# A change to a kernel

A Trainium2 kernel in Tile. Each change is traced through the code before it is run; then its result is given, and at the end why.

## The inputs

From the reference program:

~~~python
D_MODEL = 1024
BATCH = 1
SEQ = 256
DEPTH = 4
N_MIXERS = 3
D_INNER = D_MODEL
PLE_DIM = 256
CONV_WIDTH = 3
SSM_GROUP = 16
SSM_STATE = 64
SSM_GROUPS = D_INNER // SSM_GROUP
DT_MIN = 1e-3
DT_MAX = 1e-1
RWKV_HEAD = 64
RWKV_HEADS = D_INNER // RWKV_HEAD
DECAY_LORA = 64
ICLR_LORA = 64
RWKV_GN_EPS = 64e-5
LN_EPS = 1e-5
DN_ALPHA = (2 * DEPTH) ** 0.25
DN_BETA = (8 * DEPTH) ** -0.25
N_CONV = (DEPTH + 2) // 3
N_SSM = (DEPTH + 1) // 3
N_RWKV = DEPTH // 3
DEPTH_2 = 2
GRID_W = 64
CTX_LEN = 256
HEAD_DIM = 64
Q_BLOCK = 128
EPS = 1e-6
ROPE_THETA = 10000.0
D_FF = 2816
ADA_STD = 0.02
N_MOD = 9
A_HEADS = 8
A_KV_HEADS = 2
B_HEADS = 8
B_NOPE = 64
B_ROPE = 32
B_VDIM = 64
B_KV_RANK = 256
B_QK = B_NOPE + B_ROPE
C_HEADS = 8
C_DK = 64
C_DV = 64
C_CHUNK = 64
D_HEADS = 8
D_WIN_H = 8
D_WIN_W = 16
N_EVEN = (DEPTH_2 + 1) // 2
N_ODD = DEPTH_2 // 2
A_QW = A_HEADS * HEAD_DIM
A_KVW = A_KV_HEADS * HEAD_DIM
B_QW = B_HEADS * B_QK
AB_IN = A_QW + 2 * A_KVW + B_QW + B_KV_RANK + B_ROPE
def setup_inputs(seed=0):
    out = dict(first_inputs(seed))
    for name, value in second_inputs(seed + 1).items():
        if name != "x":
            out[name + "_2"] = value
    return out
def setup_inputs(seed=0):
    import zlib
    import numpy as np
    out = dict(_drawn_inputs(seed))
    spreads = {}
    factors = {'ssm_lam_re': 64.0,
     'ssm_lam_im': 64.0,
     'ssm_log_dt': 64.0,
     'ssm_b_re': 64.0,
     'ssm_b_im': 64.0,
     'ssm_c_re': 64.0,
     'ssm_c_im': 64.0,
     'ssm_w_glu': 3.661,
     'ssm_b_glu': 8.0,
     'rwkv_w1': 8.0,
     'rwkv_w2': 8.0,
     'rwkv_a0': 8.0,
     'rwkv_a1': 8.0,
     'rwkv_a2': 8.0,
     'rwkv_k_k': 8.0,
     'rwkv_k_a': 8.0,
     'rwkv_lnx_g': 8.0,
     'rwkv_lnx_b': 8.0,
     'ab_a_qn_2': 8.0,
     'ab_a_kn_2': 8.0,
     'ab_b_qn_2': 8.0,
     'ab_b_kn_2': 8.0,
     'ab_b_kvn_2': 8.0,
     'hgrn_lb_2': 5.909,
     'cd_c_gn_2': 5.783,
     'cd_d_qn_2': 8.0,
     'cd_d_kn_2': 8.0,
     'cd_d_rpb_2': 23.068}
    for name, (base, spread) in spreads.items():
        noise = np.random.default_rng([zlib.crc32(name.encode()), seed]).standard_normal(out[name].shape)
        drawn = base * np.exp(spread * noise) if base else spread * noise
        out[name] = jnp.asarray(drawn.astype(out[name].dtype))
    for name, factor in factors.items():
        out[name] = (out[name] * factor).astype(out[name].dtype)
    return out
~~~

## The kernel

This version passes the check below. Parts that the changes do not touch are left out, as marked.

~~~python
import itertools
from contextlib import ExitStack
import numpy as np
import concourse.bass as bass
import concourse.tile as tile
from concourse import mybir
F32 = mybir.dt.float32
F32R = mybir.dt.float32r
BF16 = mybir.dt.bfloat16
U8 = mybir.dt.uint8
AF = mybir.ActivationFunctionType
ALU = mybir.AluOpType
AX = mybir.AxisListType
PSUM = bass.MemoryType.PSUM
D = 1024
S = 256
NCH = D // 128
ALPHA = 8 ** 0.25
MAGIC = 12582912.0
TWO_PI = 6.2831853
# ... lines 21 to 31 left out
def blocks(tl, mt=1):
    n, k, _ = tl.shape
    t = tl.reshape(n // mt, mt, k // 128, 128, 128)
    return np.ascontiguousarray(t.transpose(0, 3, 2, 1, 4)).reshape(n // mt, 128, -1)
def wblocks(w, cols=None, mt=1):
    cols = range(0, w.shape[1], 128) if cols is None else cols
    return blocks(tiles_of(w, cols), mt)
def wsplit(w):
    h = w.shape[0] // 2
    b = np.stack([wblocks(w[:h], mt=2), wblocks(w[h:], mt=2)], axis=1)
    return np.ascontiguousarray(b).reshape(-1, 128, b.shape[-1])
def fcols(v):
    v = np.asarray(v)
    return v.reshape(-1, v.shape[-1] // 128, 128).transpose(2, 0, 1).reshape(128, -1)
def tok(x):
    return np.ascontiguousarray(x.T.reshape(-1, 128, x.shape[0]).transpose(1, 0, 2))
class Cols:
    def __init__(self):
        self.at, self.parts, self.n = {}, [], 0
    def add(self, name, a):
        a = np.asarray(a, np.float32)
        self.at[name] = self.n
        self.parts.append(a)
        self.n += a.shape[1]
    def array(self):
        return np.ascontiguousarray(np.concatenate(self.parts, axis=1))
def constants():
    groups = {}
    c = groups["base"] = Cols()
    c.add("ident", np.eye(128))
# ... lines 62 to 67 stand in the diff
    c = groups["rwkv"] = Cols()
    s_, t_ = np.arange(64)[:, None], np.arange(64)[None, :]
    strict, incl = (s_ < t_) * 1.0, (s_ <= t_) * 1.0
    c.add("p1mask", np.block([[strict, incl], [strict, incl]]))
    two = lambda m: np.kron(np.eye(2), m)
    c.add("ltmask", two(strict.T))
    c.add("eye", np.tile(np.eye(64), (2, 1)))
    for lv in range(6):
        b = 1 << lv
        m = (s_ // (2 * b) == t_ // (2 * b)) & (s_ // b % 2 == 0) & (t_ // b % 2 == 1)
        c.add(f"lv{lv}", np.tile(m * 1.0, (2, 1)))
    c.add("lvT0", two(((s_ == t_ + 1) & (s_ % 2 == 1)) * 1.0))
    c = groups["rwkv"]
    c.add("restart", np.broadcast_to((np.arange(S) % 64 != 0) * 1.0, (128, S)))
    c = groups["second"] = Cols()
# ... lines 83 to 85 left out
    ca, sa, ra = rope_head(64)
    cb, sb, rb = rope_head(32)
    c.add("cos_a", np.tile(ca.T, (2, 1)))
    c.add("sin_a", np.tile(sa.T, (2, 1)))
    c.add("rot_a", np.kron(np.eye(2), ra))
    full = lambda v, fill: np.concatenate([np.full((64, S), fill), v.T, np.full((32, S), fill)])
    c.add("cos_b", full(cb, 1.0))
# ... lines 93 to 101 left out
def rope_head(dim):
# ... lines 103 to 110 left out
    cc, sc = one(t % 64, dim // 2)
# ... lines 112 to 117 left out
    return np.concatenate([cr, cc], -1), np.concatenate([sr, sc], -1), m
def pack(inp):
# ... lines 120 to 124 left out
    order = [q * D + m * 128 for m in range(NCH) for q in (1, 2, 3, 0)]
# ... lines 126 to 132 left out
    st = lambda v: np.asarray(v).reshape(32, 128).T
# ... lines 134 to 136 left out
    p.add("lam_re", st(a["ssm_lam_re"][0]))
    p.add("lam_im", st(a["ssm_lam_im"][0]))
    p.add("log_dt", st(np.repeat(a["ssm_log_dt"][0][:, None], 64, 1)))
    p.add("ssm_d", fcols(a["ssm_d"][0]))
    p.add("b_glu", fcols(a["ssm_b_glu"][0]))
    bc = np.zeros((4, 128, 32, 32), np.float32)
    for e in range(2):
        for q, n in enumerate(("ssm_b_re", "ssm_b_im")):
            bc[q, e * 64:e * 64 + 64, :, e * 16:e * 16 + 16] = a[n][0, e::2].transpose(1, 0, 2)
        for q, n in enumerate(("ssm_c_re", "ssm_c_im")):
# ... lines 147 to 152 left out
    w1 = np.zeros((D, 256), np.float32)
# ... lines 154 to 161 left out
    o["cond"] = np.concatenate([a["c_2"], a["c_ctx_2"].reshape(1, D)])
    p.add("ada_b", fcols(a["ada_b_2"]))
    F = 2816
    for l in range(2):
        w = a["ada_w_2"][l]
        o[f"ada{l}"] = np.ascontiguousarray(w.T).reshape(72, 128, D)
        for h in range(2):
            w1, w3 = (tiles_of(a[n][l, h], range(0, F, 128)) for n in ("ffn_w1_2", "ffn_w3_2"))
            o[f"ffn_in{l}{h}"] = blocks(np.stack([w1, w3], axis=1).reshape(44, D, 128))
            w2 = a["ffn_w2_2"][l, h]
            for j, (r0, r1) in enumerate(FFN_PARTS):
# ... lines 173 to 175 left out
    z = lambda n: np.zeros((D, n), np.float32)
# ... lines 177 to 185 left out
    two = lambda v: np.tile(np.asarray(v).reshape(-1, 1), (2, 1))
# ... lines 187 to 195 left out
    row, col = t // 64, t % 64
    left = np.clip(col - 8, 0, 48)
    dr = row[None, :] - row[:, None] + 7
    dc = col[None, :] - col[:, None] + 15
    inside = (col[None, :] >= left[:, None]) & (col[None, :] < left[:, None] + 16)
# ... lines 201 to 203 left out
    for n, v in (("rwkv_lnx_g", fcols(a["rwkv_lnx_g"][0])), ("ln_g", fcols(a["ln_g"])), ("norm_g", fcols(a["norm_g_2"])), ("a_qn", two(a["ab_a_qn_2"][0])), ("a_kn", two(a["ab_a_kn_2"][0])),
                 ("b_qn", pad(a["ab_b_qn_2"][0])), ("b_kn", pad(a["ab_b_kn_2"][0])), ("c_gn", two(a["cd_c_gn_2"][0])), ("d_qn", two(a["cd_d_qn_2"][0])), ("d_kn", two(a["cd_d_kn_2"][0])),
# ... lines 206 to 213 left out
TABLES = dict(exp=(AF.Exp, AF.Tanh), sig=(AF.Tanh, AF.Sigmoid), ln=(AF.Ln, AF.Exp), trig=(AF.Sin,), gelu=(AF.Gelu_apprx_tanh, AF.Tanh), silu=(AF.Silu, AF.Tanh, AF.Sin))
BANKS = dict(mm=3, st=1, ca=2, cb=2)
class Stream:
# ... lines 217 to 229 left out
    def wants_shared(self):
        return isinstance(self.req, tuple) and self.req[0] in self.shared
# ... lines 232 to 235 left out
    def step(self):
        if not isinstance(self.req, tuple):
# ... lines 238 to 240 left out
        if shared and key in self.cache:
            w = self.cache.pop(key)
        else:
# ... lines 244 to 246 left out
            elif shared and self.keeps():
# ... lines 248 to 251 left out
def free_size(ap):
    n = 1
    for d in ap.shape[1:]:
        n *= d
    return n
class Model:
    def __init__(self):
        self.writes, self.used, self.rings = {}, {}, {}
    def box(self, ap):
        (ps, pn), *free = ap.ap
        p, f = divmod(ap.offset, ps) if ps else (0, ap.offset)
        return p, p + pn, f, f + 1 + sum((n - 1) * abs(k) for k, n in free)
# ... lines 264 to 276 left out
    def free(self, key, bufs):
# ... lines 278 to 285 left out
class Engine:
# ... lines 287 to 289 left out
    def place(self, ready, dur):
        for i, (s, e) in enumerate(self.gaps):
            start = max(s, ready)
            if start + dur <= e:
                self.gaps[i:i + 1] = [g for g in ((s, start), (start + dur, e)) if g[1] > g[0] + 0.05]
                return start + dur
        start = max(self.t, ready)
        if start > self.t + 0.05:
            self.gaps.append((self.t, start))
        self.t = start + dur
        return self.t
    def any_time(self, dur):
        now = self.net.now()
        self.gaps = [g for g in self.gaps if g[1] > now - EARLY]
        self.place(now - EARLY, dur)
    def __getattr__(self, name):
        f, net = getattr(self.eng, name), self.net
        def call(*args, **kw):
# ... lines 308 to 312 left out
            end = self.place(max(m.ready(v, self) for v in ins + outs), self.fixed + free_size(outs[0]) / self.rate)
# ... lines 314 to 318 left out
            return f(**kw)
        return call
class TensorE:
    def __init__(self, net):
        self.net, self.t = net, net.nc.tensor
    def count(self, dur, out, ins):
        net = self.net
        m = net.model
        net.idle += max([0.0] + [m.ready(v, self) - net.now() for v in ins + [out]])
        net.cost += dur
# ... lines 329 to 340 stand in the diff
        self.t.matmul(out, lhsT=lhsT, rhs=rhs, start=start, stop=stop)
    def transpose(self, out, in_, ident):
        self.count(0.11, out, [in_])
        self.t.transpose(out, in_, ident)
class Net:
    def __init__(self, tc, ap, pat, cat, es):
        self.tc, self.nc, self.ap, self.pat, self.cat = tc, tc.nc, ap, pat, cat
        nc = self.nc
        self.cost = self.idle = 0.0
        self.T = TensorE(self)
        self.V, self.A = Engine(self, nc.vector, 0.07, 960.0, 0.25), Engine(self, nc.scalar, 0.1, 1200.0, 0.15)
        self.model, self.end = Model(), 0.0
        self.const = self.pool(es, "const", 1)
        self.cs = {}
        self.pr = self.const.tile([128, ap["params"].shape[1]], F32, name="pr")
# ... lines 356 to 359 left out
        for i, e in enumerate((1e-5, 1e-6, 64e-5, MAGIC, 1.5707963)):
# ... lines 361 to 369 left out
        self.junk = self.few.tile([128, D], BF16, name="junk")
        self.side, self.next = None, 0.0
        self.pre = None
        self.parts, self.stage = [0, 0], ""
        self.sums = {}
# ... lines 375 to 385 left out
    def ps(self, pool="mm"):
        return self.model.alloc(self.psum[pool].tile([128, 512], F32, name="ps_" + pool), pool, BANKS[pool])
    def slot(self, i, shape, name, dt=F32):
        return self.model.alloc(self.slots.tile([128, *shape], dt, name=name, tag=f"s{i}"), i, 1)
    def pair(self, i, j, name):
        return tuple(self.slot(k, [NCH, S], f"{name}_{q}", F32R) for k, q in ((i, "hi"), (j, "lo")))
    def tmp(self, tag, n=S):
        b = 2 if tag in ("td", "te") else 3
        return self.model.alloc(self.t1.tile([128, n], F32, name=tag, bufs=b), tag, b)
    def big(self, name):
        self.second = self.model.alloc(self.const.tile([128, 2304], F32, name=name, tag="second"), "second", 1)
        return self.second
# ... lines 398 to 401 left out
    def consts(self, group, tile_=None):
        src = self.ap["const_" + group]
        self.cs[group] = self.const.tile([128, src.shape[1]], F32, name="cs_" + group) if tile_ is None else tile_
        self.nc.sync.dma_start(out=self.cs[group], in_=src)
    def c(self, name, n=128, off=0):
        g, k = self.cat[name]
        return self.cs[g][:, k + off:k + off + n]
    def p(self, name, off=0, n=1):
        k = self.pat[name] + off
        return self.pr[:, k:k + n]
    def act(self, out, in_, func, **kw):
        if func == AF.Ln and self.acts != "ln":
            self.tc.keep_in_program_order(self.A.preload_act_table_set("natural_log_exp_and_others"))
            self.acts = "ln"
            i = self.A.activation(out=out, in_=in_, func=func, **kw)
            self.tc.keep_in_program_order(i)
            return i
        if func not in TABLES.get(self.acts, ()):
            self.acts = next((n for n, t in TABLES.items() if func in t), self.acts)
        return self.A.activation(out=out, in_=in_, func=func, **kw)
# ... lines 422 to 439 left out
    def par(self, gens, width, last=None, most=3):
        todo, live = iter(gens), []
        last = [last, 0.0, None] if last else None
        while True:
            while len(live) < width and (not live or self.chains < most):
                g = next(todo, None)
                if g is None:
                    break
                live.append([g, 0.0, None])
                self.chains += 1
            both = live + ([last] if last else [])
            if not both:
                return
            c = next((c for c in both if c[1] <= self.now()), None)
            if c is None:
                yield Until(max(min(c[1] for c in both), self.now() + 0.01))
                continue
            self.end = self.now()
            try:
                y = c[0].send(c[2])
            except StopIteration:
                if c is last:
                    last = None
                else:
                    live.remove(c)
                    self.chains -= 1
                continue
            c[2] = None
            if isinstance(y, tuple):
                c[2] = yield y
            else:
                c[1] = y if isinstance(y, Until) else self.end
    def get(self, req):
# ... lines 473 to 482 left out
        nc.scalar.activation(out=hi[:, :n], in_=w[:, :n], func=AF.Copy)
# ... lines 484 to 488 left out
    def split(self, x, hi, lo):
        self.A.activation(out=hi, in_=x, func=AF.Copy)
        self.V.tensor_tensor(out=lo, in0=x, in1=hi.bitcast(F32), op=ALU.subtract)
    def mm3(self, out, w, x, m=0, k0=0, start=True, stop=True):
        T = self.T
        if not isinstance(w, tuple):
            for k in range(w.shape[1]):
                T.matmul(out, lhsT=w[:, k, m * 128:(m + 1) * 128], rhs=x[:, k0 + k], start=start and k == 0, stop=stop and k == w.shape[1] - 1)
            return
        (wh, wl), (xh, xl) = w, x
        kc = wh.shape[1]
# ... lines 500 to 505 left out
    def mm3g(self, out, w, x, m=0):
        n = (w[0] if isinstance(w, tuple) else w).shape[1]
        f = lambda t, k: t[:, k:min(k + PIECE, n)]
        for k in range(0, n, PIECE):
            if k and self.fine:
                yield Until(self.now())
            part = tuple(f(t, k) for t in w) if isinstance(w, tuple) else f(w, k)
            self.mm3(out, part, x, m, k, k == 0, k + PIECE >= n)
    def mm3t(self, out, x, w, t0, k0=0, start=True, stop=True):
        T = self.T
        (wh, wl), (xh, xl) = w, x
        kc = wh.shape[1]
# ... lines 518 to 523 left out
        return self.slot(slots[0], [NCH, S], what) if name in RAW else self.pair(*slots, what)
    def put(self, dst, k, tmp, f):
        if isinstance(dst, tuple):
            f(tmp)
            self.split(tmp, dst[0][:, k], dst[1][:, k])
        else:
            f(dst[:, k])
    def linear(self, name, x, take, kc=8, mt=1, tiles=None):
        n = self.ap[name].shape[0]
# ... lines 533 to 540 left out
    def bsum(self, lhsT, src, nch, n=S):
        ps = self.ps(min(("st", "mm"), key=lambda n: max(self.model.free(n, BANKS[n]) + 0.1, self.now())))
# ... lines 543 to 545 left out
    def rsqrt(self, ms, eps, scale=1.0):
        V = self.V
        y, t = self.tmp("tc"), self.tmp("tc")
        self.act(y, ms, AF.Ln, bias=self.fixed[eps] if eps else 0.0, scale=scale)
        self.act(y, y, AF.Exp, scale=-0.5)
        self.A.activation(out=t, in_=y, func=AF.Square)
        V.scalar_tensor_tensor(out=t, in0=ms, scalar=eps / scale, in1=t, op0=ALU.add, op1=ALU.mult)
        V.scalar_tensor_tensor(out=y, in0=t, scalar=3.0 / scale, in1=y, op0=ALU.subtract, op1=ALU.mult)
# ... lines 554 to 562 left out
        self.A.activation(out=t[:, k], in_=x, func=AF.Square)
    def load_x(self):
        x = self.xp.tile([128, NCH, S], F32, name="x")
        hi, lo = self.pair(0, 1, "x0")
        for h in range(4):
            s = slice(2 * h, 2 * h + 2)
# ... lines 569 to 578 left out
    def conv(self, X, j):
# ... lines 580 to 582 left out
        st = {}
        def take(t, ps):
            m, q = divmod(t, 4)
            if q == 0:
                st["cg"] = self.tmp("ta")
                self.A.activation(out=st["cg"], in_=ps, func=AF.Copy)
            elif q == 1:
                u = self.tmp("tb", S + 2)
                nc.gpsimd.memset(u[:, 0:2], 0.0)
                self.V.tensor_tensor(out=u[:, 2:], in0=st["cg"], in1=ps, op=ALU.mult)
                c = st["c"] = self.tmp("ta")
                k = lambda i: self.p("conv_k", (j * 3 + i) * NCH + m)
                self.A.activation(out=c, in_=u[:, 0:S], func=AF.Copy, scale=k(0))
                self.V.scalar_tensor_tensor(out=c, in0=u[:, 1:S + 1], scalar=k(1), in1=c, op0=ALU.mult, op1=ALU.add)
                self.V.scalar_tensor_tensor(out=c, in0=u[:, 2:S + 2], scalar=k(2), in1=c, op0=ALU.mult, op1=ALU.add)
            elif q == 2:
                st["z"] = self.tmp("te")
                self.act(st["z"], ps, AF.Silu)
                self.V.tensor_tensor(out=st["c"], in0=st["c"], in1=st["z"], op=ALU.mult)
            else:
                c = st["c"]
# ... lines 604 to 617 left out
    def ple_proj(self, i):
# ... lines 619 to 622 left out
        for k in range(2):
            pf = t[:, 0, k] if raw else self.tmp("te")
# ... lines 625 to 627 left out
        yield from self.linear(f"ple_proj{i}", t[:, 0] if raw else (t[:, 0], t[:, 1]), lambda m, ps: self.A.activation(out=pp[:, m], in_=ps, func=AF.Copy), 2, 4)
        return pp
    def ple_norm(self, R, i, split=True, free=2):
# ... lines 631 to 633 left out
        total = self.slot(free, [S], "total")
        def take(m, ps):
            t = self.tmp("ta")
            self.act(t, ps, AF.Tanh, scale=0.5)
# ... lines 638 to 656 left out
        xs = self.pair(0, 1, "xs") if split else None
        for k in range(NCH):
            self.V.scalar_tensor_tensor(out=r[:, k], in0=r[:, k], scalar=self.p("ln_g", i * NCH + k), in1=rstd, op0=ALU.mult, op1=ALU.mult)
            self.A.activation(out=x[:, k], in_=r[:, k], func=AF.Identity, bias=self.p("ln_b", i * NCH + k))
            if split:
                self.split(x[:, k], xs[0][:, k], xs[1][:, k])
        self.hold -= 1
        yield 6.0
        return x, xs
    def ssm_prep(self):
# ... lines 667 to 673 stand in the diff
        small = lambda: (lambda k: t11[:, k:k + 32])(1024 + 32 * next(cnt))
        tt = lambda o, a, b, op: V.tensor_tensor(out=o, in0=a, in1=b, op=op)
        MUL, ADD, SUB = ALU.mult, ALU.add, ALU.subtract
        half_pi = self.fixed[1.5707963]
        lr, li = self.p("lam_re", n=32), self.p("lam_im", n=32)
        rho, f2 = (self.few.tile([128, 32], F32, name=n) for n in ("rho", "f2"))
        dt, er, f, k = (small() for _ in range(4))
        self.act(dt, self.p("log_dt", n=32), AF.Exp)
        tt(er, lr, dt, MUL)
        self.act(rho, er, AF.Exp)
        tt(f, li, dt, MUL)
        V.tensor_scalar(out=f, in0=f, scalar1=0.15915494309189535, scalar2=None, op0=MUL)
        V.tensor_scalar(out=k, in0=f, scalar1=MAGIC, scalar2=MAGIC, op0=ADD, op1=SUB)
        tt(f, f, k, SUB)
        s1, c1, xr, xi, den, cr, ci, t = (small() for _ in range(8))
        self.act(s1, f, AF.Sin, scale=TWO_PI / 2)
        A.activation(out=c1, in_=f, func=AF.Abs)
        self.act(c1, c1, AF.Sin, scale=-TWO_PI / 2, bias=half_pi)
        tt(xr, s1, s1, MUL)
        tt(xr, xr, rho, MUL)
        V.tensor_scalar(out=t, in0=rho, scalar1=-1.0, scalar2=None, op0=ADD)
        V.scalar_tensor_tensor(out=xr, in0=xr, scalar=-2.0, in1=t, op0=MUL, op1=ADD)
        tt(xi, s1, c1, MUL)
        V.scalar_tensor_tensor(out=xi, in0=xi, scalar=2.0, in1=rho, op0=MUL, op1=MUL)
        tt(den, lr, lr, MUL)
        tt(t, li, li, MUL)
        tt(den, den, t, ADD)
        V.reciprocal(out=den, in_=den)
        tt(cr, xr, lr, MUL)
        tt(t, xi, li, MUL)
        tt(cr, cr, t, ADD)
# ... lines 705 to 707 left out
        tt(ci, ci, t, SUB)
        tt(ci, ci, den, MUL)
        ar, c2r, c2i = (small() for _ in range(3))
        V.tensor_scalar(out=ar, in0=xr, scalar1=1.0, scalar2=None, op0=ADD)
        tt(c2r, ar, cr, MUL)
        tt(t, xi, ci, MUL)
        tt(c2r, c2r, t, SUB)
        tt(c2i, ar, ci, MUL)
        tt(t, xi, cr, MUL)
        tt(c2i, c2i, t, ADD)
        tt(rho, rho, rho, MUL)
        tt(f2, f, f, ADD)
        V.tensor_scalar(out=k, in0=f2, scalar1=MAGIC, scalar2=MAGIC, op0=ADD, op1=SUB)
        tt(f2, f2, k, SUB)
        sq = lambda i: self.slot(i, [2, 32, 32], f"ssm_s{i}")
        bm, bbar, cm, ca = sq(6), sq(7), sq(13), sq(12)
        btmp = t11[:, :1024].rearrange("p (j h) -> p j h", j=32)
        bT = [self.slot(4 + i, [2, NCH, 128], f"bT{i}") for i in range(2)]
        gm = t11[:, :1024].rearrange("p (c n) -> p c n", c=NCH)
        for q in (2, 3, 0, 1):
            yield 4.0
            nc.sync.dma_start(out=(bm, cm)[q // 2][:, q % 2], in_=self.ap["ssm_bc"][q].rearrange("p (j h) -> p j h", j=32))
        merge = lambda t: t.rearrange("p j h -> p (j h)")
        def complex_mul(out, m, vr, vi):
            for h in (slice(0, 16), slice(16, 32)):
                b = lambda v: v[:, h].unsqueeze(2).to_broadcast([128, 16, 32])
                tt(out[:, 0, h], m[:, 0, h], b(vr), MUL)
                tt(btmp[:, h], m[:, 1, h], b(vi), MUL)
                tt(out[:, 0, h], out[:, 0, h], btmp[:, h], SUB)
# ... lines 737 to 739 left out
                tt(out[:, 1, h], out[:, 1, h], btmp[:, h], ADD)
                yield 4.0
        yield 2.0
        yield from complex_mul(ca, cm, ar, xi)
        for m_ in (cm, ca):
            A.activation(out=m_[:, 1], in_=m_[:, 1], func=AF.Copy, scale=-1.0)
        for s_, (vr, vi) in ((1, (c2r, c2i)), (0, (cr, ci))):
            yield from complex_mul(bbar, bm, vr, vi)
            for q in range(2):
                for h in range(2):
                    ps = self.ps("ca")
                    for j in range(4):
                        c = 4 * h + j
                        T.transpose(ps[:, j * 128:j * 128 + 128], merge(bbar[:, q, 4 * c:4 * c + 4]), self.c("ident"))
                    A.activation(out=merge(bT[s_][:, q, 4 * h:4 * h + 4]), in_=ps, func=AF.Copy)
            if s_ == 0:
                for h in range(2):
                    ps = self.ps("ca")
                    for j in range(4):
# ... lines 759 to 767 stand in the diff
        V, A, T = self.V, self.A, self.T
        N = S // 2
        tt = lambda o, a, b, op: V.tensor_tensor(out=o, in0=a, in1=b, op=op)
        MUL, ADD, SUB = ALU.mult, ALU.add, ALU.subtract
        half_pi = self.fixed[1.5707963]
        while self.pre is None:
            next(self.side)
        tsh, t11, rho, f2, bT, gm, ca, cm = self.pre
        full = lambda i, n: self.slot(i, [NCH, S], n)
        u, sz = full(8, "u"), full(9, "sz")
        def take(m, ps):
            if m < NCH:
                A.activation(out=u[:, m], in_=ps, func=AF.Copy)
            else:
                self.act(sz[:, m - NCH], ps, AF.Silu)
        tiles, came = [0, 1] + [t for c in range(NCH) for t in ([c + 2] if c < 6 else []) + [NCH + c]], []
        def project():
# ... lines 785 to 847 stand in the diff
        ys = y if raw else self.pair(0, 1, "ys")
        for c in range(NCH):
            self.tc.keep_in_program_order(self.act(y[:, c], y[:, c], AF.Gelu_apprx_tanh))
            if not raw:
                self.split(y[:, c], ys[0][:, c], ys[1][:, c])
        yield 4.0
        g = self.operand("ssm_out", (2, 3), "g")
        hb = self.few.tile([128, NCH], F32, name="hb")
        V.tensor_scalar(out=hb, in0=self.p("b_glu", n=NCH), scalar1=0.5, scalar2=None, op0=MUL)
        def take_g(m, ps):
            th = self.tmp("ta")
            self.act(th, ps, AF.Tanh, scale=0.5, bias=hb[:, m:m + 1])
            V.scalar_tensor_tensor(out=th, in0=th, scalar=1.0, in1=y[:, m], op0=ADD, op1=MUL)
# ... lines 861 to 864 left out
    HALVES = (slice(0, 64), slice(64, 128))
    def rwkv(self, X):
# ... lines 867 to 869 left out
        V, A, T, G = self.V, self.A, self.T, nc.gpsimd
        MUL, ADD, SUB = ALU.mult, ALU.add, ALU.subtract
        I32 = mybir.dt.int32
        cs = self.slot(13, [2048], "rwkv_c")
        n = self.ap["const_rwkv"].shape[1]
        self.consts("rwkv", cs[:, :n])
        lora = cs[:, n:n + 2 * S].rearrange("p (q t) -> p q t", q=2)
        G.memset(lora, 0.0)
        sv = [self.slot(11 + i, [2, D], f"sv{i}") for i in range(2)]
# ... lines 879 to 886 left out
        V.tensor_scalar(out=ka, in0=self.p("rwkv_k_a", n=NCH), scalar1=0.5, scalar2=None, op0=MUL)
        V.tensor_scalar(out=ka1, in0=ka, scalar1=-1.0, scalar2=1.0, op0=MUL, op1=ADD)
        V.tensor_scalar(out=hw0, in0=self.p("rwkv_w0", n=NCH), scalar1=0.5, scalar2=None, op0=MUL)
        V.tensor_scalar(out=ha0, in0=self.p("rwkv_a0", n=NCH), scalar1=0.5, scalar2=None, op0=MUL)
        def shift(dx, i):
            V.tensor_tensor(out=dx[:, i, 1:], in0=x[:, i, :S - 1], in1=x[:, i, 1:], op=SUB)
            V.tensor_scalar(out=dx[:, i, 0:1], in0=x[:, i, 0:1], scalar1=-1.0, scalar2=None, op0=MUL)
        def mix(dx, n, m, i):
            t = self.tmp("ta")
            V.scalar_tensor_tensor(out=t, in0=dx[:, i], scalar=self.p("rwkv_mu", n * NCH + i), in1=x[:, i], op0=MUL, op1=ADD)
# ... lines 897 to 909 left out
        pairs = {}
        def take(dst, n, slots):
            def f(i, ps):
                A.activation(out=dst[:, i], in_=ps, func=AF.Copy)
                if i == 0:
                    pairs[n] = self.pair(*slots, "mix")
                mix(dx, n, pairs[n], i)
            return f
        def low_rank(q, m):
# ... lines 919 to 921 left out
            self.act(lora[hd[q], q], ps[:64, :S], AF.Tanh if q == 0 else AF.Copy)
        yield from self.linear("rwkv_r", ms, take(r, 1, (2, 3)))
        yield from self.linear("rwkv_k", pairs[1], take(k, 2, (0, 1)))
        mv = pairs[2]
        for b in range(4):
            if b in (0, 2):
                ms = mixed(dx, 4 + b // 2, (2, 3))
            pss = [self.ps("ca") for tk in range(2)]
# ... lines 930 to 933 left out
            for tk in range(2):
                for h in range(2):
                    for e in range(2):
                        A.activation(out=hsel(svc(2 * tk + h)[hd[e], b * 256:b * 256 + 256], e), in_=hsel(pss[tk][hd[h], :256], e), func=AF.Copy)
            if b % 2:
                yield from low_rank(b // 2, ms)
        sets = []
        self.drain()
        for q in range(3):
            a = self.slot(2 * q, [2048], f"rw_a{q}") if q < 2 else self.big("rw_a2")[:, :2048]
            b = self.slot((1, 3, 10)[q], [2048], f"rw_b{q}")
            s_ = dict(arz=a[:, :1024], bk=a[:, 1024:1792], rate=a[:, 1792:2048], tag=("ca", "cb", "mm")[q])
            s_.update({n: b[:, 512 * i:512 * i + 512] for i, n in enumerate(("lt", "xi", "xt", "t1"))})
            G.memset(s_["arz"], 0.0)
            sets.append(s_)
        free = list(range(3))
        C0 = -0.5 * float(np.exp(-0.5))
        ch = lambda t: t.rearrange("p (c t) -> p c t", c=4)
        spare = lambda f: (sets[f % 3]["xi"][:, S:], sets[f % 3]["rate"])
        def rates(fs):
            w2 = [self.tmp("ta") for f in fs]
            for f, w in zip(fs, w2):
                nc.sync.dma_start(out=w[:, :128], in_=self.ap["rwkv_w2"][:, f * 128:f * 128 + 128])
            for f, w in zip(fs, w2):
                ps = self.ps("st")
                for q in range(2):
                    T.matmul(ps[:, q * S:q * S + S], lhsT=w[:, :128], rhs=lora[:, q], start=True, stop=True)
                for q, b in enumerate((hw0, ha0)):
                    self.act(spare(f)[q], ps[:, q * S:q * S + S], AF.Tanh, scale=0.5, bias=b[:, f:f + 1])
        rates(range(3))
        def heads(f):
            q_ = free.pop(0)
            d = sets[q_]
            pst = lambda: self.ps(d["tag"])
            two = lambda t: (t[:, :S], t[:, S:])
            hv = [slice(f * 128 + 64 * e, f * 128 + 64 * e + 64) for e in range(2)]
            (lw, cw), (ei, _), (kk, sq), (rn, ew) = (two(d[n]) for n in ("lt", "xi", "xt", "t1"))
            kv, bt, bv = sq, rn, r[:, f]
            tw, th = spare(f)
            V.tensor_scalar(out=kk, in0=k[:, f], scalar1=self.p("rwkv_k_k", f), scalar2=None, op0=MUL)
            A.activation(out=sq, in_=kk, func=AF.Square)
            V.tensor_scalar(out=lw, in0=tw, scalar1=C0, scalar2=C0, op0=MUL, op1=ADD)
            V.tensor_tensor_scan(out=cw, data0=self.c("restart", S), data1=lw, initial=0.0, op0=MUL, op1=ADD)
            V.tensor_tensor(out=lw, in0=cw, in1=lw, op=SUB)
# ... lines 978 to 982 left out
            self.act(ei, cw, AF.Exp, scale=-1.0)
            self.act(lw, lw, AF.Exp)
            V.scalar_tensor_tensor(out=kk, in0=kk, scalar=-(2.0 ** 35), in1=rn, op0=MUL, op1=MUL)
            arz = d["arz"].rearrange("p (c a e t) -> p c a e t", c=4, a=2, e=2)
            bk = d["bk"].rearrange("p (c a t) -> p c a t", c=4, a=3)
            V.tensor_scalar(out=kv, in0=th, scalar1=ka[:, f:f + 1], scalar2=ka1[:, f:f + 1], op0=MUL, op1=ADD)
            V.tensor_tensor(out=kv, in0=kv, in1=k[:, f], op=MUL)
            V.scalar_tensor_tensor(out=bt, in0=th, scalar=1.0, in1=kk, op0=ADD, op1=MUL)
# ... lines 991 to 993 left out
            A.activation(out=bk[:, :, 2], in_=bk[:, :, 0], func=AF.Copy)
# ... lines 995 to 997 left out
            for e in range(2):
                h = hd[e]
                V.scalar_tensor_tensor(out=arz[h, :, 0, e], in0=ch(kk)[h], scalar=-1.0, in1=ch(lw)[h], op0=MUL, op1=MUL)
# ... lines 1001 to 1006 left out
            A.activation(out=bv, in_=vt[:, :S], func=AF.Copy)
# ... lines 1008 to 1013 left out
            cm_ = lambda n, k=128: self.c(n, k).unsqueeze(1).to_broadcast([128, 4, k])
# ... lines 1015 to 1017 left out
            def both(out, f, g):
                for c in range(4):
                    for e in range(2):
                        T.matmul(out[hd[e], c * 64:c * 64 + 64], lhsT=f(c, e), rhs=g(c, e), start=True, stop=True)
            ps = pst()
            pp, pl = two(ps)
            both(pp, lambda c, e: arz[:, c, 0, e], lambda c, e: bk[:, c, 0])
            both(pl, lambda c, e: bk[:, c, 0], lambda c, e: arz[:, c, 0, e])
            twice = c4(pp).unsqueeze(2).to_broadcast([128, 4, 2, 64])
            V.tensor_tensor(out=e4(lt), in0=twice, in1=e4(cm_("ltmask")), op=MUL)
            A.activation(out=xi, in_=cm_("eye", 64), func=AF.Copy)
            V.copy_predicated(out=xi, mask=cm_("lv0", 64).bitcast(I32), data=c4(pl))
            A.activation(out=xt, in_=cm_("ident"), func=AF.Copy)
            V.copy_predicated(out=e4(xt), mask=e4(cm_("lvT0")).bitcast(I32), data=twice)
            yield 2.0
            for lv in range(1, 6):
                ps = pst()
                both(ps, lambda c, e: lt[:, c, hd[e]], lambda c, e: xi[:, c])
                A.activation(out=t1, in_=c4(ps[:, :S]), func=AF.Copy)
                yield 0.7
                ps = pst()
                both(ps, lambda c, e: xt[:, c, hd[e]], lambda c, e: t1[:, c])
# ... lines 1040 to 1047 left out
                for e in range(2):
                    A.activation(out=xt[hd[e], :, hd[e]], in_=c4(ps[:, :S])[hd[e]], func=AF.Copy)
# ... lines 1050 to 1056 left out
            for e in range(2):
# ... lines 1058 to 1060 left out
                A.activation(out=bkt[:, :, e], in_=c4(ps[:, :S]), func=AF.Copy)
# ... lines 1062 to 1065 left out
            for c in range(4):
# ... lines 1067 to 1073 left out
                A.activation(out=ba, in_=ps[:, 0:64], func=AF.Copy)
# ... lines 1075 to 1078 left out
                for e in range(2):
                    A.activation(out=v[op[e], hv[e]], in_=ps[op[e], 0:64], func=AF.Copy)
                yield 0.8
                if c < 3:
# ... lines 1083 to 1088 left out
                    else:
                        V.tensor_tensor(out=new, in0=ps[:, 0:64], in1=state, op=ADD)
# ... lines 1091 to 1097 left out
                A.activation(out=o[:, c * 64:c * 64 + 64], in_=ps[:, 0:64], func=AF.Copy)
                state = new
                yield 0.6
            sq, rn = two(d["lt"])
            mean = self.bsum(self.c("bdmean"), lambda _: o, 1)
            V.tensor_tensor(out=o, in0=o, in1=mean, op=SUB)
# ... lines 1104 to 1108 left out
            V.scalar_tensor_tensor(out=r[:, f], in0=o, scalar=self.p("rwkv_lnx_b", f), in1=bv, op0=ADD, op1=ADD)
            free.append(q_)
        self.fine = FINE & 2
        yield from self.par((heads(f) for f in range(NCH)), 3)
        self.fine = False
        self.drain()
        self.side, self.next = self.ada(self.slot(13, [2 * D], "cond1"), [(0, i, GAPS[1]) for i in range(PARTS, 9)] + [(1, i, GAPS[2 + (i > 2)]) for i in range(9)]), self.now()
# ... lines 1116 to 1121 left out
        def take_z(i, ps):
            t = self.tmp("ta")
# ... lines 1124 to 1129 left out
    def ada(self, cond, parts):
        nc = self.nc
        cb = cond[:, :2 * D].rearrange("p (s k) -> p s k", s=2)
        nc.sync.dma_start(out=cb, in_=self.ap["cond"].unsqueeze(0).to_broadcast([128, 2, D]))
        self.act(cb, cb, AF.Silu)
        for l, i, gap in parts:
            m = self.mod[:, l, i * NCH:(i + 1) * NCH]
            for t in range(NCH):
                w = self.ws.tile([128, D], F32, name="w")
                nc.sync.dma_start(out=w, in_=self.ap[f"ada{l}"][i * NCH + t])
                for s in range(2):
                    self.V.any_time(1.13)
                    nc.vector.scalar_tensor_tensor(out=self.junk, in0=w, scalar=1.0, in1=cb[:, s], op0=ALU.mult, op1=ALU.mult, accum_out=m[:, t, s:s + 1])
                if t == NCH - 1:
                    self.V.tensor_tensor(out=m, in0=m, in1=self.p("ada_b", l * 72 + i * NCH, NCH).unsqueeze(2).to_broadcast([128, NCH, 2]), op=ALU.add)
# ... lines 1145 to 1155 left out
    def norm_mod(self, l, g, i, x, s):
# ... lines 1157 to 1159 left out
        self.V.scalar_tensor_tensor(out=ga, in0=self.mod[:, l, (i + 1) * NCH:(i + 2) * NCH, s], scalar=1.0, in1=self.p("norm_g", (l * 3 + g) * NCH, NCH), op0=ALU.add, op1=ALU.mult)
# ... lines 1161 to 1164 left out
        sq = self.sums.pop(s)
# ... lines 1166 to 1168 left out
        for k in range(NCH):
            t = self.tmp("tc")
            sh = self.m(l, i, k, s)
            self.V.scalar_tensor_tensor(out=t, in0=x[:, k], scalar=ga[:, k:k + 1], in1=rs, op0=ALU.mult, op1=ALU.mult)
            self.A.activation(out=hi[:, k], in_=t, func=AF.Identity, bias=sh)
# ... lines 1174 to 1177 left out
    def ffn(self, l, h, x, s, last=False):
        nc = self.nc
        T = self.T
# ... lines 1181 to 1183 left out
        for j, (m0, m1) in enumerate(FFN_PARTS):
            for m in range(m0, m1):
# ... lines 1186 to 1188 left out
                t = self.tmp("td")
# ... lines 1190 to 1195 left out
            n = m1 - m0
# ... lines 1197 to 1201 left out
            for mt in range(NCH):
# ... lines 1203 to 1212 left out
                if m1 == 22 and not last:
# ... lines 1214 to 1223 left out
    def head_norm(self, outs, src, mean, gain, kind=None, tag="ca"):
        nc = self.nc
        V = self.V
        sq = self.tmp("ta")
        self.A.activation(out=sq, in_=src, func=AF.Square)
# ... lines 1229 to 1236 left out
        V.scalar_tensor_tensor(out=t, in0=src, scalar=gain, in1=rs, op0=ALU.mult, op1=ALU.mult)
        yield 1.6
        ps = self.ps(tag)
        self.T.matmul(ps[:, :S], lhsT=self.c("rot_" + kind), rhs=t, start=True, stop=True)
        v = self.tmp("tc")
        V.tensor_tensor(out=v, in0=ps[:, :S], in1=self.c("sin_" + kind, S), op=ALU.mult)
        V.tensor_tensor(out=t, in0=t, in1=self.c("cos_" + kind, S), op=ALU.mult)
# ... lines 1244 to 1247 left out
        ps = self.ps()
        self.mm3(ps[:, :S], w, xs)
        src = outs[0][1] if len(outs) == 1 else self.tmp("tb")
        self.A.activation(out=src, in_=ps[:, :S], func=AF.Copy)
        yield from self.head_norm(outs, src, mean, gain, kind, tag)
    def soft(self, q, k, nk, scale, pf, pt, qt, bias=None):
        nc = self.nc
        V, A, T = self.V, self.A, self.T
# ... lines 1256 to 1261 left out
        ps = self.ps("ca")
# ... lines 1263 to 1269 left out
        V.tensor_reduce(out=mx, in_=src, axis=AX.X, op=ALU.max)
        V.tensor_scalar(out=nb, in0=mx, scalar1=-sc, scalar2=None, op0=ALU.mult)
        self.act(p[:, :nk], src, AF.Exp, scale=sc, bias=nb, accum_out=sm)
        V.reciprocal(out=sm, in_=sm)
        V.tensor_scalar(out=p[:, :nk], in0=p[:, :nk], scalar1=sm, scalar2=None, op0=ALU.mult)
        yield 3.5 if bias is None else 4.3
        ps = self.ps("cb")
        for c in range(kc):
            T.transpose(ps[:, c * 128:c * 128 + 128], p[:, c * 128:c * 128 + 128], self.c("ident"))
        A.activation(out=pt[:, :kc, qs], in_=ps[:, :nk].rearrange("p (c t) -> p c t", c=kc), func=AF.Copy)
        pf.append(p)
    def attend(self, tiles, nk, pf, probs, done, begin=None):
        left, pts = {}, {}
        def chain(t, qt, e):
            q, k, v, scale, bias = tiles[t]
# ... lines 1285 to 1307 left out
    def mixer_ab(self, sh, l, x, s):
        nc = self.nc
        V, A, T = self.V, self.A, self.T
        xs = yield from self.norm_mod(l, 1, 3, x, s)
        at = slice(s * S, s * S + S)
# ... lines 1313 to 1360 left out
        yield from self.par((key(h) for h in range(8)), 2)
        yield from self.par((self.head_tile("ab_in", 9 + h, xs, [(every, qb[:, h])], self.c("b96"), self.p("b_qn"), kind("b"), tag) for h in range(8)), 2)
        yield 1.5
        ks, c0, nk = slice(s * S, 2 * S), 2 * s, (2 - s) * S
        tiles = []
# ... lines 1366 to 1370 left out
        if s:
            both = self.slot(4, [2, 2, 2, S], "pt")
# ... lines 1373 to 1385 left out
        V, A = self.V, self.A
# ... lines 1387 to 1396 left out
        tt = lambda o, a, b, op: V.tensor_tensor(out=o, in0=a, in1=b, op=op)
# ... lines 1398 to 1404 left out
        V.reciprocal(out=mx, in_=mx)
        tt(l0, l0, mx, ALU.mult)
        tt(l1, l1, mx, ALU.mult)
        V.tensor_scalar(out=fb, in0=l0, scalar1=0.5, scalar2=None, op0=ALU.mult)
# ... lines 1409 to 1413 left out
        at = slice(s * S, s * S + S)
# ... lines 1415 to 1421 left out
            ps = [self.ps(("ca", "cb")[s]) for tk in range(2)]
# ... lines 1423 to 1429 left out
        at = slice(s * S, s * S + S)
        return (self.head_tile("cd_k", t, xs, [(slice(0, 128), sh["dk"][:, t, at])], self.c("bdmean"), self.p("d_kn"), None, ("ca", "cb")[s]) for t in range(4))
    def cd_ctx(self, l):
        nc = self.nc
        V, A, T = self.V, self.A, self.T
        MUL = ALU.mult
# ... lines 1436 to 1441 left out
        left = [8]
# ... lines 1443 to 1457 left out
            ps = self.ps("cb")
# ... lines 1459 to 1462 left out
            ps = self.ps("cb")
# ... lines 1464 to 1471 left out
        yield from self.par((one(c, d) for c in range(4) for d in range(2)), 2, keys())
    def mixer_cd(self, l, x):
        nc = self.nc
        V, A, T, G = self.V, self.A, self.T, nc.gpsimd
        MUL, ADD = ALU.mult, ALU.add
        I32 = mybir.dt.int32
        tt = lambda o, a, b, op: V.tensor_tensor(out=o, in0=a, in1=b, op=op)
        hs = yield from self.norm_mod(l, 1, 3, x, 0)
# ... lines 1480 to 1510 left out
        def hgrn():
            for c2 in range(2):
                at = ats[c2]
                cs = slice(2 * c2, 2 * c2 + 2)
# ... lines 1515 to 1561 left out
            for c2 in range(2):
                for cc in range(2):
                    c, at = 2 * c2 + cc, ats[c2]
                    cs = slice(2 * c2, 2 * c2 + 2)
# ... lines 1566 to 1581 left out
        free = []
# ... lines 1583 to 1594 left out
        tiles = [(lambda e, t=t: dq[:, t, e], lambda e, t=t: dk[:, t], lambda e, c, t=t: vv(c)[:, 512 + 128 * t + 64 * e:576 + 128 * t + 64 * e], 64 ** -0.5, lambda e, qt, t=t: self.ap["cd_bias"][2 * t + e][:, qt]) for t in range(4)]
        nat = self.attend(tiles, 2 * S, free, lambda t: self.slot(5, [2, 4, S], "pt"), take, begin)
        yield from self.par(itertools.chain([hgrn()], nat, (split_out(t) for t in range(4))), 3, rest())
# ... lines 1598 to 1658 left out
~~~

## The check

Each version is built for the chip and then run in the instruction-level simulator with its race detector on. The run must end, and the outputs must be finite and agree with the reference within bounds. A version can fail by a data race, a semaphore race, a deadlock, NaN or inf, wrong values, a read of memory that it has not written, or a refusal by the build. The simulator fills memory that was never written with NaN and refuses most reads of bytes that still belong to an earlier tile. Tile gives a tile its slot at its first write; tiles of one tag take their slots in the order in which the code first writes them, while other ready work may be reordered; a deadlock over slots is found when the kernel is built.

## Change 1, to the kernel above

~~~diff
--- before.py
+++ after.py
@@ -62,6 +62,7 @@
     c.add("mean", np.full((128, 128), 1.0 / D))
     c = groups["ssm"] = Cols()
     c.add("tshift", np.broadcast_to(np.arange(S // 2) - S // 4, (128, S // 2)))
+    c.add("bd32", np.kron(np.eye(4), np.ones((32, 32))))
     c = groups["base"]
     bd = np.kron(np.eye(2), np.ones((64, 64)))
     c.add("bdmean", bd / 64)
@@ -329,12 +330,12 @@
         for v in ins:
             m.read(v, net.now())
         m.write(out, net.now(), self, 0.08)
-    def matmul(self, out, lhsT, rhs, start, stop):
+    def matmul(self, out, lhsT, rhs, start, stop, share=1):
         n, m = free_size(rhs), out.ap[0][1]
         if rhs.dtype == F32R:
             dur = n / 2400.0
-        elif m > 64:
-            dur = max(n, 128) / 600.0
+        elif m > 64 or share > 1:
+            dur = max(n, 128) / 600.0 / share
         else:
             dur = 0.06 + max(n, 32) / (1200.0 if m > 32 else 2400.0)
         self.count(dur + 0.002, out, [lhsT, rhs])
@@ -667,7 +668,7 @@
         nc = self.nc
         V, A, T = self.V, self.A, self.T
         N = S // 2
-        tsh = self.second[:, 2 * D:2 * D + N]
+        tsh = self.second[:, 2 * D:2 * D + N + 128]
         self.consts("ssm", tsh)
         t11 = self.slot(11, [2048], "ssm_s11")
         cnt = itertools.count()
@@ -759,9 +760,9 @@
                         c = 4 * h + j
                         for q in range(2):
                             T.matmul(ps[:, j * 128:j * 128 + 128], lhsT=merge(bbar[:, q, 4 * c:4 * c + 4]), rhs=merge(cm[:, q, 4 * c:4 * c + 4]), start=q == 0, stop=q == 1)
-                    A.activation(out=merge(gm[:, 4 * h:4 * h + 4]), in_=ps, func=AF.Copy)
+                    tt(gm[:, 4 * h:4 * h + 4], ps.rearrange("p (c n) -> p c n", c=4), self.c("bd32").unsqueeze(1).to_broadcast([128, 4, 128]), MUL)
             yield 3.0
-        self.pre = tsh, t11, rho, f2, bT, gm, ca, cm
+        self.pre = tsh[:, :N], t11, rho, f2, bT, gm, ca, cm
     def ssm(self, X):
         nc = self.nc
         x, xs = X
@@ -785,63 +786,66 @@
             for t in tiles:
                 yield from self.linear("ssm_in", xs or x, take, tiles=(t,))
                 came.append(t)
-        um = self.slot(6, [2, 2, 4, N], "um")
-        nc.gpsimd.memset(um, 0.0)
         y = full(10, "y")
         cn = self.slot(3, [2, 32, 32], "cn")
         for r, cc in ((0, ca), (1, cm)):
             A.activation(out=cn[:, r], in_=cc[:, 1], func=AF.Copy, scale=-1.0)
-        t1_ = self.slot(7, [2048], "ssm_s1")
-        sets = [t1_[:, :1024], t1_[:, 1024:], t11[:, 1024:]]
-        free = list(range(3))
-        yps, left = {}, {c: 4 for c in range(NCH)}
+        sets = [tuple(self.slot(k, [2048], f"ssm_m{k}") for k in ks) for ks in ((0, 1), (6, 7))]
+        free = list(range(2))
         halves = lambda t: t.rearrange("p (t r) -> p r t", r=2)
         two = lambda t: t.rearrange("p (q t) -> p q t", q=2)
-        def pairs(j):
-            c, i = divmod(j, 4)
+        lanes = [slice(32 * i, 32 * i + 32) for i in range(4)]
+        def group(c):
             while c not in came:
                 yield Until(self.now() + 0.3)
             q_ = free.pop(0)
-            m1, m2, cs, w = (two(sets[q_][:, 256 * q:256 * q + 256]) for q in range(4))
-            rows = slice(32 * i, 32 * i + 32)
-            uc = um[:, c % 2]
-            A.activation(out=uc[rows, :, i], in_=halves(u[rows, c]), func=AF.Copy)
-            v, kk = m2[:, 0], m2[:, 1]
-            A.activation(out=v, in_=tsh, func=AF.Identity, scale=f2[:, j:j + 1])
+            a, b = sets[q_]
+            m1, m2, w = (t.rearrange("p (i q t) -> p i q t", i=4, q=2) for t in (a[:, :1024], a[:, 1024:], b[:, :1024]))
+            co, si = (b[:, 1024 + 512 * k:1536 + 512 * k].rearrange("p (i t) -> p i t", i=4) for k in range(2))
+            v, kk = (a[:, 1024 + 512 * k:1536 + 512 * k].rearrange("p (i t) -> p i t", i=4) for k in range(2))
+            uc = two(self.tmp("ta"))
+            A.activation(out=uc, in_=halves(u[:, c]), func=AF.Copy)
+            for i in range(4):
+                A.activation(out=v[:, i], in_=tsh, func=AF.Identity, scale=f2[:, 4 * c + i:4 * c + i + 1])
             A.activation(out=kk, in_=v, func=AF.Identity, bias=self.fixed[MAGIC])
             V.scalar_tensor_tensor(out=v, in0=kk, scalar=MAGIC, in1=v, op0=SUB, op1=SUB)
-            self.act(cs[:, 1], v, AF.Sin, scale=-TWO_PI)
+            self.act(si, v, AF.Sin, scale=-TWO_PI)
             A.activation(out=v, in_=v, func=AF.Abs)
-            self.act(cs[:, 0], v, AF.Sin, scale=-TWO_PI, bias=half_pi)
-            co, si = (cs[:, q:q + 1].to_broadcast([128, 2, N]) for q in range(2))
+            self.act(co, v, AF.Sin, scale=-TWO_PI, bias=half_pi)
+            both = lambda t: t.unsqueeze(2).to_broadcast([128, t.shape[1], 2, N])
             yield 2.0
-            b = two(self.ps("ca")[:, :S])
+            ps = [self.ps(("ca", "cb")[i % 2])[:, :S] for i in range(4)]
             for q in range(2):
                 for r in range(2):
-                    T.matmul(b[:, q], lhsT=bT[1 - r][:, q, c], rhs=uc[:, r, i], start=r == 0, stop=r == 1)
-            tt(m1, b, co, MUL)
-            tt(m2, b, si, MUL)
-            tt(w[:, 0], m1[:, 0], m2[:, 1], ADD)
-            tt(w[:, 1], m2[:, 0], m1[:, 1], SUB)
-            for q in range(2):
-                V.tensor_tensor_scan(out=w[:, q], data0=rho[:, j:j + 1].to_broadcast([128, N]), data1=w[:, q], initial=0.0, op0=MUL, op1=ADD)
-            tt(m1, w, co, MUL)
-            tt(m2, w, si, MUL)
+                    for i, l in enumerate(lanes):
+                        T.matmul(two(ps[i])[:, q], lhsT=bT[1 - r][l, q, c], rhs=uc[l, r], start=r == 0, stop=r == 1, share=4)
+            for i in range(4):
+                A.activation(out=w[:, i], in_=two(ps[i]), func=AF.Copy)
+            tt(m1, w, both(co), MUL)
+            tt(m2, w, both(si), MUL)
+            tt(w[:, :, 0], m1[:, :, 0], m2[:, :, 1], ADD)
+            tt(w[:, :, 1], m2[:, :, 0], m1[:, :, 1], SUB)
+            for i in range(4):
+                for q in range(2):
+                    x_ = w[:, i, q]
+                    V.tensor_tensor_scan(out=x_, data0=rho[:, 4 * c + i:4 * c + i + 1].to_broadcast([128, N]), data1=x_, initial=0.0, op0=MUL, op1=ADD)
+            tt(m1, w, both(co), MUL)
+            tt(m2, w, both(si), MUL)
             yield 4.0
-            if c not in yps:
-                yps[c] = self.ps("cb")
-            yp = two(yps[c][:, :S])
-            T.matmul(yp[rows, 0], lhsT=gm[:, c, rows], rhs=uc[:, 0, i], start=True, stop=False)
+            yp = two(self.ps("st")[:, :S])
+            for i in range(4):
+                T.matmul(yp[lanes[i], 0], lhsT=gm[:, c, lanes[i]], rhs=uc[:, 0], start=True, stop=False, share=4)
             for r, cc in ((0, ca), (1, cm)):
                 n = N - 1 + r
-                for k, (l_, m_) in enumerate(((cc[:, 0, j], m1[:, 0]), (cc[:, 0, j], m2[:, 1]), (cc[:, 1, j], m2[:, 0]), (cn[:, r, j], m1[:, 1]))):
-                    T.matmul(yp[rows, r, N - n:], lhsT=l_, rhs=m_[:, :n], start=r == 1 and k == 0, stop=k == 3)
+                for k in range(4):
+                    for i in range(4):
+                        j = 4 * c + i
+                        l_, m_ = ((cc[:, 0, j], m1[:, i, 0]), (cc[:, 0, j], m2[:, i, 1]), (cc[:, 1, j], m2[:, i, 0]), (cn[:, r, j], m1[:, i, 1]))[k]
+                        T.matmul(yp[lanes[i], r, N - n:], lhsT=l_, rhs=m_[:, :n], start=r == 1 and k == 0, stop=k == 3, share=4)
             free.append(q_)
-            left[c] -= 1
-            if left[c] == 0:
-                V.scalar_tensor_tensor(out=halves(y[:, c]), in0=halves(u[:, c]), scalar=self.p("ssm_d", c), in1=two(yps.pop(c)[:, :S]), op0=MUL, op1=ADD)
+            V.scalar_tensor_tensor(out=halves(y[:, c]), in0=halves(u[:, c]), scalar=self.p("ssm_d", c), in1=yp, op0=MUL, op1=ADD)
         self.fine = FINE & 1
-        yield from self.par((pairs(j) for j in range(32)), 3, project())
+        yield from self.par((group(c) for c in range(NCH)), 2, project())
         self.fine = False
         yield 1.0
         raw = "ssm_glu" in RAW
~~~

### Trace

1. The hunks, in order.
- constants: group "ssm" gains `bd32`, 128 columns, so it is 256 wide.
- `TensorE.matmul`: new `share` argument, cost model only.
- ssm_prep: `tsh` widens to `second[:, 2048:2304]`.
- ssm_prep: the `gm` evacuation becomes a VectorE multiply of `ps` by `bd32`; `self.pre` carries `tsh[:, :N]`.
- ssm: `um` (slot 6, memset), `t1_` (slot 7) and `t11[:, 1024:]` go. `sets` takes slots 0, 1, 6, 7. `pairs(j)` becomes `group(c)`: `uc` from tag "ta", four PSUM tiles from "ca"/"cb", row-tiled matmuls, `yp` from "st", `par` width 2.

2. Constants. `big` allocates `[128, 2304]`, and 2048 + 128 + 128 = 2304, so `tsh` ends on the last column. The DMA moves 256 columns into 256. `c("bd32")` is `tsh[:, 128:256]`, written by that DMA before the multiply. The multiply has one PSUM input and one SBUF input, both from partition 0, shapes [128, 4, 128]: legal on VectorE. `gm` aliases `btmp`; its VectorE neighbours are the `complex_mul` uses of `btmp` in the same tile `t11`, a tracked dependency.

3. Is the mask right? `gm[:, c]` is the product over 128 partitions of four merged j blocks, so its row index is (j, h) and its column index (j', h'). Before, `uc[:, 0, i]` was zero outside rows 32i..32i+32, which kept only j = j' = i. Now `rhs=uc[:, 0]` is full and `kron(eye(4), ones(32, 32))` zeroes j ≠ j'. The sum is the same.

4. First matmuls. `bT[s][:, q, c]` is the transpose of `merge(bbar[:, q, 4c:4c+4])`: partitions (i, h), columns state. Slicing `[l, q, c]` with `uc[l, r]` gives K = 32, M = 128, N = 128, the same terms the zeroed `um` selected. `lhsT` and `rhs` both start at 0, 32, 64, 96, which the Trainium skill, "TensorE: Matmul & The Clock Gate", gives as the row tile positions. `uc` is written whole by the Copy before use.

5. Banks of those matmuls. Different row tiles of one tiling mode must not write the same quadrant of one bank together. `ps` holds four tiles: i = 0 "ca", 1 "cb", 2 "ca", 3 "cb". `BANKS` gives 2 each, so all four are live in four banks. Per bank the order is q0r0 start, q0r1, q1r0 start, q1r1. The second start clears bits over columns 0..128, whose group is complete; data stays. All four writes of a bank come from one row tile. The evacuations `w[:, i]` follow with no yield between, so the next group's `ps` wait only on ScalarE copies already written. The projection's PSUM comes from `linear`, whose lines are left out.

6. Aliasing in a set. `a`: m1 = 0..1024, m2 = 1024..2048, v = 1024..1536, kk = 1536..2048. `b`: w = 0..1024, co = 1024..1536, si = 1536..2048. v and kk are dead once `co` is written; m2 overwrites them afterwards. m1 and m2 are written whole from w, then w is rewritten from them, scanned, and read again. For c = 7, i = 3 the index is 31 of 32 in `f2`, `rho`, `cc`. Every read has a writer.

7. `yp`. One "st" bank. Four starts write quadrants 0..3, columns 0..128, each clearing only its own quadrant. r = 0: n = 127, columns 1..128 accumulate, four k per lane. r = 1, k = 0: start on columns 128..256 after r = 0 is issued in full; matmuls run in program order. These are column tiles with K = 128 into disjoint quadrants, which may share a bank. The reader follows in the same segment, so the single slot turns over cleanly.

8. Tag "ta", 3 buffers. `uc` lives from the start of a group to its `gm` matmul. Two groups are live at most, and `take` here uses no tmp. Group 2's `uc` is written after a group has ended, so three slots suffice.

9. Slots 6 and 7. These held `bm` and `bbar`, last read in ssm_prep before `self.pre` is set, and the loop `while self.pre is None` precedes. Free.

10. Slots 0 and 1. Who holds them on entry? `ple_norm` has `xs = self.pair(0, 1, "xs") if split else None`, and `pair` uses tags s0, s1 with one buffer each. `project()` reads `xs or x` in `linear("ssm_in", ...)` for all 16 tiles. The old sets avoided both slots, and `ys = self.pair(0, 1, "ys")` comes only after `par`. If `xs` is a pair, `ssm_m0` and `ssm_m1` get their slots only when `xs` is released, after the last projection tile.

11. Is `xs` a pair here? The call of `ple_norm` and the set `RAW` are left out. The printed default is `split=True`; the printed `xs or x` allows None. Both cases are run.

12. Case pair. `tiles` = 0, 1, 2, 8, 3, 9, 4, 10, 5, 11, 6, 12, 7, 13, 14, 15. Group 0 starts once tile 0 has come and pops set 0: its first write `v[:, 0]` to s0 waits for the reads of tile 15. Group 1 pops set 1 and can start. Tile may reorder ready work, so the late projection tiles can be moved ahead unless a tag ties them behind group 0. The projection writes `u`, `sz` (slots 8, 9, held already), weight tiles and PSUM. If its PSUM is the default "mm", no group uses that tag. "ta": `uc` of group 0 takes a slot and holds it; group 2's takes the third; the projection's printed lines need none. Group 1's `ps` queue behind group 0's; the projection does not wait on them. `keep_in_program_order` is used only for Ln and the later Gelu. On printed lines no cycle closes: the groups merely stall until the projection ends. A cycle would need the weight fetch or the side stream to share a tag with the groups, and those lines are left out.

13. Case None. Slots 0 and 1 hold tiles of the earlier layer. `x` comes from the left-out part of `ple_norm`; in `load_x` it lives in pool `xp`, not in a slot. No printed read of s0 or s1 falls inside `par`, so the sets get their slots at once.

14. After `par`. `ys` or later tiles in s0, s1 follow the last readers: the `yp` matmuls for s0, the last multiplies `tt(m1, w, both(co), MUL)` and `tt(m2, w, both(si), MUL)` for s1. Removed waits: the `um` memset, now unneeded since no zero rows are read. Space is unchanged: 8 KiB slots, as `[NCH, S]` already requires.

15. Weighing. Values, banks, bits and first writes close in steps 2 to 8. The riskiest new access is the write of `v` into slot 0 while `project()` may still read `xs`; Tile's release of the one-buffer tag orders it, and step 12 finds no printed line that ties the projection behind a group. Second is the row-tiled matmul, closed by `self.ps(("ca", "cb")[i % 2])` with two banks each. A slot deadlock remains possible through unseen lines, a refusal of the tile at partition 96 less so. The forecast is a pass.

Verdict before the run: it passes the check (chance of passing: 66 in 100).

### Result

The version passed the check. It also gave the right result on a Trainium2 chip.

## Why change 1 passed

A near version failed with a data race:

~~~text
PsumBankConflict: PSUM bank conflict (core 0): PE WRITE(ps_ca_2232) and the earlier PE WRITE(ps_ca_2232) both use PSUM bank 4, partitions 0-31, and nothing orders them: the earlier instruction is PE instruction #1284 and engine PE is only synchronized with PE instructions through #1261. PSUM collision: two Tensor Engine matmuls from different row tiles (stationary operands at SBUF partitions 0 and 64, tiling mode 32x128) write the same PSUM bank quadrant (partitions 0-127 and 0-127) without ordering. The PE array runs different row tiles of one tiling mode concurrently; on trn2 this is NRT error 1004 (PSUM_COLLISION) at 4 or more fp32 columns per matmul and silently wrong sums at 1-2 columns [cut]
~~~

From that version to this one (the hunks that bear on the fault; 2 others are left out):

~~~diff
--- before.py
+++ after.py
@@ -816,20 +815,18 @@
             both = lambda t: t.unsqueeze(2).to_broadcast([128, t.shape[1], 2, N])
             yield 2.0
-            ps = [self.ps(("ca", "cb")[q_]).rearrange("p (i q t) -> p i q t", i=2, q=2) for h in range(2)]
-            for g in range(2):
-                for q in range(2):
-                    for r in range(2):
-                        for h in range(2):
-                            i = lanes[2 * g + h]
-                            T.matmul(ps[h][:, g, q], lhsT=bT[1 - r][i, q, c], rhs=uc[i, r], start=r == 0, stop=r == 1, share=2)
-            for h in range(2):
-                hs = slice(2 * h, 2 * h + 2)
-                tt(m1[:, hs], ps[h], both(co[:, hs]), MUL)
-                tt(m2[:, hs], ps[h], both(si[:, hs]), MUL)
+            ps = [self.ps(("ca", "cb")[i % 2])[:, :S] for i in range(4)]
+            for q in range(2):
+                for r in range(2):
+                    for i, l in enumerate(lanes):
+                        T.matmul(two(ps[i])[:, q], lhsT=bT[1 - r][l, q, c], rhs=uc[l, r], start=r == 0, stop=r == 1, share=4)
+            for i in range(4):
+                A.activation(out=w[:, i], in_=two(ps[i]), func=AF.Copy)
+            tt(m1, w, both(co), MUL)
+            tt(m2, w, both(si), MUL)
             tt(w[:, :, 0], m1[:, :, 0], m2[:, :, 1], ADD)
             tt(w[:, :, 1], m2[:, :, 0], m1[:, :, 1], SUB)
             for i in range(4):
                 for q in range(2):
-                    x_ = w[:, place(i), q]
+                    x_ = w[:, i, q]
                     V.tensor_tensor_scan(out=x_, data0=rho[:, 4 * c + i:4 * c + i + 1].to_broadcast([128, N]), data1=x_, initial=0.0, op0=MUL, op1=ADD)
             tt(m1, w, both(co), MUL)
~~~

The riskiest place is the new row-tiled matmul in `group(c)`: `lhsT=bT[1 - r][l, q, c]` and `rhs=uc[l, r]` start at partitions 0, 32, 64, 96, with K = 32 and 128 output partitions. The Trainium skill, "PSUM — Partial Sum Buffer", states that different row tiles may not use one PSUM bank at the same time and that software must order them. The message states the same rule, and shows that queue order on PE does not count.

The line that keeps it right is `ps = [self.ps(("ca", "cb")[i % 2])[:, :S] for i in range(4)]`. With `BANKS` at `ca=2, cb=2`, four live tiles sit in four banks, one row tile each.

The near version took two tiles, `for h in range(2)`, and wrote `ps[h][:, g, q]` from `lanes[2 * g + h]`. So `ps[0]` received lane 0 (g = 0) and lane 2 (g = 1): stationary operands at partitions 0 and 64, both into `ps_ca_2232`, bank 4, as the message reports. Disjoint columns do not help, since the conflict is per bank and quadrant. At 128 columns per matmul the message gives error 1004 on trn2 (not run on a chip).

The `yp` matmuls share one "st" bank safely: K = 128, column tiles, disjoint quadrants.

The trace in hindsight. Step 5 decided it: four tiles, four banks, one row tile per bank. Step 5's "The second start clears bits over columns 0..128" is true, but names only the part of the cleared region that holds the q = 0 result. A start clears the bits of the whole 2 KiB bank, 512 fp32 columns, on all four quadrants written; q = 0 is complete by then, so the conclusion stands.

Steps 11 to 13 rested on left-out lines (`RAW`, the `ple_norm` call, `linear`), and step 12 guessed "mm" for the projection. The run shows no slot deadlock over s0 and s1, but not which case holds. The build accepted the tile at partition 96, and the chip run gave the right result.

To carry over. When a change slices `lhsT` and `rhs` to 32-partition row tiles of one tiling mode whose outputs share a quadrant, list for each PSUM tile which row tiles write it, and check that each has its own live tile within the pool's bank count, or that a wait or an explicit drain orders them; separate columns of one bank are not enough.
